# A change to a kernel

A Trainium2 kernel in Tile. Each change is traced through the code before it is run; then its result is given, and at the end why.

## The inputs

From the reference program:

~~~python
D_MODEL = 1024
BATCH = 1
SEQ = 256
DEPTH = 2
GRID_W = 64
CTX_LEN = 256
CHUNK = 128
GM_HEADS = 4
GM_HD = 64
GM_W = GM_HEADS * GM_HD
ATT_HEADS = 8
KV_HEADS = 2
HEAD_DIM = 64
Q_PER_KV = ATT_HEADS // KV_HEADS
ATT_W = ATT_HEADS * HEAD_DIM
KV_W = KV_HEADS * HEAD_DIM
WINDOW = 128
ROPE_BASE = 10000.0
SSM_HEADS = 4
SSM_HD = 64
SSM_W = SSM_HEADS * SSM_HD
SSM_GROUPS = 2
SSM_STATE = 128
BC_W = SSM_GROUPS * SSM_STATE
CONV_K = 5
XBC_W = SSM_W + 2 * BC_W
MIX_W = GM_W + ATT_W + SSM_W
IN_SIZES = (GM_W, GM_W, ATT_W, KV_W, KV_W, SSM_W, XBC_W, 2 * SSM_HEADS)
IN_W = 2 * GM_W + ATT_W + 2 * KV_W + SSM_W + XBC_W + 2 * SSM_HEADS
D_FF = 2816
N_EXPERTS = 8
TOP_K = 2
N_DENSE = (DEPTH + 1) // 2
N_MOE = DEPTH // 2
EPS = 1e-6
kernel_name = "hybrid_parallel_mixer_dit_trunk"
~~~

The reference program's inputs, by name, type and shape:

~~~text
x: float32 [1, 256, 1024]
c: float32 [1, 1024]
ctx: float32 [1, 256, 1024]
c_ctx: float32 [1024]
w_mod: float32 [2, 1024, 6144]
b_mod: float32 [2, 6144]
norm1_g: float32 [2, 1024]
norm2_g: float32 [2, 1024]
w_in: float32 [2, 1024, 2312]
w_out: float32 [2, 1024, 1024]
gm_v_g: float32 [2, 256]
gm_ws: float32 [2, 4, 128, 128]
gm_bs: float32 [2, 4, 128]
att_q_g: float32 [2, 64]
att_k_g: float32 [2, 64]
att_sink: float32 [2, 8]
ssm_conv_w: float32 [2, 5, 768]
ssm_conv_b: float32 [2, 768]
ssm_dt_bias: float32 [2, 2, 4]
ssm_a_log: float32 [2, 2, 4]
ssm_d: float32 [2, 4]
ssm_norm_g: float32 [2, 256]
ffn_w_gate: float32 [1, 1024, 2816]
ffn_w_up: float32 [1, 1024, 2816]
ffn_w_down: float32 [1, 2816, 1024]
moe_router: float32 [1, 1024, 8]
moe_w_gate: float32 [1, 8, 1024, 2816]
moe_w_up: float32 [1, 8, 1024, 2816]
moe_w_down: float32 [1, 8, 2816, 1024]
~~~

## The kernel

This version passes the check below. Parts that the changes do not touch are left out, as marked.

~~~python
import contextlib
from contextlib import ExitStack
import numpy as np
import concourse.bass as bass
import concourse.tile as tile
from concourse import mybir
F32 = mybir.dt.float32
F32R = mybir.dt.float32r
I32 = mybir.dt.int32
U32 = mybir.dt.uint32
AF = mybir.ActivationFunctionType
ALU = mybir.AluOpType
AX = mybir.AxisListType.X
PSUM = bass.MemoryType.PSUM
P = 128
D = 1024
KB = D // P
# ... lines 18 to 21 left out
NE = 8
# ... lines 23 to 27 left out
CONV_K = 5
GD = 264
# ... lines 30 to 32 left out
for _n, _w in (("ident", P), ("ones", P), ("tri_f", P), ("tri_b", P), ("block", P), ("rot", P), ("swap", P),
               ("iota", P), ("mask0", P), ("mask1", P), ("cos", LAT), ("sin", LAT)):
# ... lines 35 to 43 left out
def shape_constants():
# ... lines 45 to 65 left out
    put("iota", np.broadcast_to(i[None, :], (P, P)))
# ... lines 67 to 71 left out
    row, col = (t // 64).astype(f32), (t % 64).astype(f32)
# ... lines 73 to 82 left out
def pack(inp):
# ... lines 84 to 86 left out
    def fm(v):
        n = v.shape[-1] // P
        v = v.reshape(v.shape[:-1] + (n, P))
# ... lines 90 to 110 left out
    for n, src in (("dt_bias", "ssm_dt_bias"), ("a_log", "ssm_a_log"), ("sink", "att_sink")):
        put(n, np.broadcast_to(a[src].reshape(1, 16), (P, 16)))
# ... lines 113 to 136 left out
    mo[:, :, 2] = a["moe_w_down"][0].reshape(NE, NCH, 2, P, D).transpose(0, 1, 3, 2, 4).reshape(NE, NCH, P, 2048)
# ... lines 138 to 140 left out
class Order:
    def __init__(self):
        self.clk = 0.0
        self.chains = []
        self.seq = 0
    def spawn(self, gen, prio=5):
        self.seq += 1
        self.chains.append([prio, self.seq, self.clk, gen])
    def _step(self, c):
        try:
            c[2] = self.clk + next(c[3])
        except StopIteration:
            self.chains.remove(c)
    def poll(self):
        while True:
            ready = [c for c in self.chains if c[2] <= self.clk]
# ... lines 157 to 159 left out
    def wait(self, cond):
        self.poll()
        for _ in range(200000):
# ... lines 163 to 165 left out
            self.clk = max(self.clk, min(c[2] for c in self.chains))
# ... lines 167 to 176 left out
class Weights:
# ... lines 178 to 182 left out
        self.raw, self.hl, self.at = {}, {}, {}
    def _load(self):
        i = self.i_load
        _, src, width, _ = self.items[i]
        net = self.net
        if isinstance(src, tuple):
            _, p, c, j = src
            src = net.d["moe"][0, c, j] if p == NE - 1 else net.d["moe"][bass.ds(net.expert(p), 1), c, j].rearrange("e p f -> p (e f)")
        n = self.nload % self.nraw
        self.nload += 1
        pool, bufs = (net.wp, net.nraw) if n < net.nraw else (net.mk, net.MKRAW) if n < net.nraw + net.MKRAW else \
            (net.mp, self.nraw - net.nraw - net.MKRAW)
        t = pool.tile([P, WW if pool is net.wp else 2048], F32, tag="raw", name="wraw", bufs=bufs)
        net.nc.sync.dma_start(t[:, :width], src)
        self.raw[i] = t
        self.at[i] = net.o.clk
        self.raw_live += 1
        self.i_load += 1
    def _split(self):
        i = self.i_split
        _, _, width, split = self.items[i]
        self.i_split += 1
        if not split:
# ... lines 206 to 211 left out
        pool, bufs = (net.wp, 2) if n < 2 else (net.mp, self.nhi - 2)
        ww = WW if pool is net.wp else 2048
# ... lines 214 to 216 left out
        for h in range(n):
            cs = slice(width // n * h, width // n * (h + 1))
            nc.scalar.activation(hi[:, cs], t[:, cs], AF.Copy)
            nc.vector.tensor_tensor(lo[:, cs], t[:, cs], hi[:, cs].bitcast(F32), op=ALU.subtract)
        self.hi_live += 1
        if split > 1:
# ... lines 223 to 227 left out
    def advance(self, need=-1):
        while True:
# ... lines 230 to 235 left out
            if i < self.i_load and (not self.items[i][3] or self.hi_live < self.nhi and
                                       (i <= need or self.net.o.clk - self.at[i] > self.net.LAG[self.net.routed])):
# ... lines 238 to 259 left out
class Net:
# ... lines 261 to 265 left out
    def dump(self, name, ap, src=slice(None)):
        if name in self.dbg:
            self.nc.sync.dma_start(self.dbg[name][:, src] if src != slice(None) else self.dbg[name], ap)
    def G(self, shape=None, dt=F32, name="g"):
        return self.gp.tile(shape or [P, 512], dt, tag="g", name=name)
    def bulk(self, name):
        return self.pp.tile([P, 512], F32, tag="b", name=name, bufs=self.nb)
    def bank(self, name="ps"):
        return self.pp.tile([P, 512], F32, tag="c", name=name, bufs=self.nc_banks)
    def small(self, shape, name, dt=F32, bufs=2):
        return self.sp.tile(shape, dt, tag=name, name=name, bufs=bufs)
    def once(self, shape, name, dt=F32):
        return self.small(shape, name, dt, 1)
    def mm(self, out, l, r, start, stop):
        n = 1
        for x in r.shape[1:]:
            n *= x
        f = 1 if (l.dtype == F32R and n >= 256) else 4
        self.o.clk += f * max(n, 64) * 0.000422 + 0.002
        self.nc.tensor.matmul(out, l, r, start=start, stop=stop)
    def tp(self, out, src, n=P):
        self.o.clk += 0.11
        ident = self.c("ident")
        self.nc.tensor.transpose(out, src, ident if n == P else ident[0:n, 0:n])
    def c(self, name, a=0, b=None):
        o, w = CONSTS[name]
        return self.const[:, o + a:o + (w if b is None else b)]
    def par(self, name, a=0, b=None):
        o, w = PARAMS[name]
        return self.params[:, o + a:o + (w if b is None else b)]
# ... lines 296 to 326 left out
    def load_table(self):
        ins = getattr(self.last_act, "ins", self.last_act)
        if ins is None:
# ... lines 330 to 333 left out
    def split(self, hi, lo, src):
        self.nc.scalar.activation(hi, src, AF.Copy)
        self.nc.vector.tensor_tensor(lo, src, hi.bitcast(F32), op=ALU.subtract)
    def mods(self, l, ns):
        ps = self.bulk("modp")
        for i, n in enumerate(ns):
            if l == 0 and 0 < n < 4:
                self.o.clk += self.SU
                yield
            halves = [self.w.get(("mod", l, n, h)) for h in range(2)]
            for h in range(2):
                for g in range(4):
                    self.mm(ps[32 * g:32 * g + 32, :], self.csil[:, 2 * g + h, 6 - 2 * i:38 - 2 * i],
                            halves[h][:, 512 * g:512 * g + 512], i == 0 and h == 0, i == len(ns) - 1 and h == 1)
                    if g < 3:
                        self.o.clk -= 0.86
            self.w.done(2)
            yield
        rows = self.G(name="modrows")
        self.nc.scalar.activation(rows, ps, AF.Copy)
        self.o.spawn(self.mods_end(l, ns, rows), 1)
        yield
    def mods_end(self, l, ns, rows):
        nc = self.nc
        yield 0.8
        pt = self.bank("modt")
        for j in range(4):
            self.tp(pt[:, P * j:P * j + P], rows[:, P * j:P * j + P])
        m = self.modT[l]
        src = pt.rearrange("p (b g m) -> p b m g", b=4, g=4)
        for i, n in enumerate(ns):
            nc.vector.tensor_reduce(m[:, 4 * n:4 * n + 4, :], src[:, :, 2 * i:2 * i + 2, :], axis=AX, op=ALU.add)
        a, b = 4 * ns[0], 4 * ns[-1] + 4
        nc.vector.tensor_tensor(m[:, a:b, :], m[:, a:b, :],
                                self.par("b_mod", 48 * l + a, 48 * l + b).unsqueeze(2).to_broadcast([P, b - a, 2]), op=ALU.add)
        self.mods_done |= {(l, n) for n in ns}
    def norm(self, l, which, xready, halves=False):
        nc = self.nc
        ps = self.pp.tile([P, 512], F32, tag="n", name="ssq", bufs=1)
# ... lines 373 to 379 left out
        last = KB - 2 if halves else KB
        for k in range(last):
            yield from until(lambda: all((k, s) in xready for s in range(2)))
            if k % 2:
                sq = sums(k, 0, T)
                if halves:
# ... lines 386 to 399 left out
        def apply(ks, s, r):
            cs = slice(256 * s, 256 * s + 256)
            for k in ks:
                u = self.G(name="nu")
                nc.vector.scalar_tensor_tensor(u[:, cs], self.xT[k][:, cs], sc[:, k, s:s + 1], r, op0=ALU.mult, op1=ALU.mult)
                sh = m[:, a + k, s:s + 1]
                hi, lo = his[k][:, cs], los[k][:, cs]
                nc.scalar.activation(hi, u[:, cs], AF.Identity, bias=sh)
                if k % 2:
                    nc.scalar.activation(u[:, cs], u[:, cs], AF.Identity, bias=sh)
                    nc.gpsimd.tensor_tensor(lo, u[:, cs], hi.bitcast(F32), op=ALU.subtract)
                else:
                    nc.vector.scalar_tensor_tensor(lo, u[:, cs], sh, hi.bitcast(F32), op0=ALU.add, op1=ALU.subtract)
        if halves:
            for s in (1, 0):
# ... lines 415 to 417 left out
                if s == 1:
# ... lines 419 to 421 left out
                    r1 = self.rsqrt(ps[:, c0:c0 + 256], 1.0 / D, 256)[:, :256]
                    if mods_in():
                        sc = self.scales(l, which)
            if sc is None:
# ... lines 426 to 431 left out
            r0 = self.rsqrt(ps[:, :256], 1.0 / D, 256)[:, :256]
# ... lines 433 to 437 left out
        r = self.rsqrt(ps, 1.0 / D, T)
# ... lines 439 to 445 left out
    def scales(self, l, which):
        sc = self.small([P, KB, 2], "sc")
        gain = self.par("g1" if which == 0 else "g2", KB * l, KB * l + KB)
        self.nc.vector.scalar_tensor_tensor(sc, self.modT[l][:, 24 * which + 8:24 * which + 16, :], 1.0,
                                            gain.unsqueeze(2).to_broadcast([P, KB, 2]), op0=ALU.add, op1=ALU.mult)
# ... lines 451 to 467 left out
        ps = [self.bulk(n) for n in names]
# ... lines 469 to 475 left out
        self.ps = ps
    def mixer_fg(self, l):
# ... lines 478 to 489 left out
        o.wait(lambda: self.act is not None)
# ... lines 491 to 510 left out
    def fg_kv(self, l, act, y0):
# ... lines 512 to 514 left out
        self.nc.scalar.activation(vraw, vps, AF.Copy)
# ... lines 516 to 526 left out
    def fg_g(self, l, act, y0):
# ... lines 528 to 530 left out
        for tp in range(2):
            g = self.G(name="gv") if tp >= y0 // CTX else None
            for i in range(2):
# ... lines 534 to 537 left out
                if g is not None:
                    nc.scalar.activation(g[:, 256 * i:256 * i + 256], ps[:, :256], AF.Copy)
# ... lines 540 to 545 left out
    def fg_x(self, l, act, y0, c):
# ... lines 547 to 550 left out
        if all(t is not None for t in self.xbc):
# ... lines 552 to 558 left out
    def evac(self, name, y0):
        ts = []
        for j in range(2):
            t = self.G(name=name)
            self.nc.scalar.activation(t[:, y0:], self.ps[j][:, :T - y0], AF.Copy)
            ts.append(t)
        return ts
    def silus(self):
# ... lines 567 to 571 left out
        if sz is None:
            yield from until(lambda: self.sz is not None)
# ... lines 574 to 581 left out
    def outproj(self, l):
# ... lines 583 to 586 left out
        def split():
            for i in order:
                yield from until(lambda: self.mix[i] is not None)
                hi = self.G(dt=F32R, name="ahi")
                lo = self.G(dt=F32R, name="alo")
                self.split(hi[:, y0:], lo[:, y0:], self.mix[i][:, y0:])
                self.dump(f"mix{l}_{i}", self.mix[i][:, y0:], slice(y0, T))
                his.append(hi)
                los.append(lo)
                yield 0.1
        o.spawn(split(), 3)
        return his, los, order
    def outproj_fg(self, l, his, los, order, lat_only):
        o, y0 = self.o, self.y0
        o.wait(lambda: len(his) == 8)
        if lat_only:
            self.kax.close()
            self.mk = self.pools.enter_context(self.tc.tile_pool(name="mk", bufs=1, side="right", reuse_waits="tile"))
# ... lines 605 to 616 left out
    def residual(self, l, which, k, ps, y0, streams=(0, 1)):
# ... lines 618 to 623 left out
    def conv(self, blk, ps, c0):
# ... lines 625 to 629 left out
        nc.scalar.activation(xp[:, s0:, 2:258], ps[:, :T - c0].rearrange("p (s t) -> p s t", t=256), AF.Copy)
        acc = self.G(name="convacc")
        av = acc.rearrange("p (s t) -> p s t", t=256)[:, s0:, :]
        o = (l * 6 + blk) * CONV_K
        mid = CONV_K // 2
        nc.scalar.activation(acc[:, c0:], ps[:, :T - c0], AF.Identity, bias=self.col("conv_b", l * 6 + blk), scale=self.col("conv_w", o + mid))
        for t in (0, 1, 3, 4):
            nc.vector.scalar_tensor_tensor(av, xp[:, s0:, t:t + 256], self.col("conv_w", o + t), av, op0=ALU.mult, op1=ALU.add)
        self.xbc[blk] = acc
# ... lines 639 to 669 left out
    def make_k(self, ps):
# ... lines 671 to 681 left out
        for kv in range(2):
            a, b = slice(64 * kv, 64 * kv + 64), slice(64 - 64 * kv, P - 64 * kv)
            nc.vector.tensor_copy(kd[kv][a, :], t[a, :])
            nc.scalar.activation(kd[kv][b, :], pw[b, :], AF.Copy)
        yield 2.0
        self.k = kd
    def make_v(self, vraw):
# ... lines 689 to 693 left out
        self.nc.scalar.activation(vtok, pv, AF.Copy)
        yield 1.0
        self.v = vtok
    def attention(self, b):
        nc, l, y0 = self.nc, self.l, self.y0
        kv = b // 2
        yield from until(lambda: self.k is not None and self.v is not None and self.q[b] is not None)
        qT, kd, vtok = self.q[b], self.k[kv], self.v
        out = self.G(name="att")
        hs = slice(8 * l + 2 * b, 8 * l + 2 * b + 2)
        def scores(s, qb):
            nk = 256 if s == 0 else 512
            q = qT[:, 256 * s - y0 + P * qb:256 * s - y0 + P * qb + P]
            mx = self.small([P, 2], "mx", bufs=4)
            S = []
            for h in range(2):
# ... lines 710 to 714 left out
                nc.vector.reduce_max(mx[:, h:h + 1], ps[:, :nk], axis=AX)
                S.append(ps)
            nm = self.small([P, 2], "nm", bufs=4)
            nc.vector.scalar_tensor_tensor(nm, mx, -0.125, self.nsink[:, hs], op0=ALU.mult, op1=ALU.min)
# ... lines 719 to 732 left out
        def turned(s, qb, pr, PT):
            nk = 256 if s == 0 else 512
            for h in range(2):
                pt = self.bank("PTp")
                for j in range(nk // P):
                    self.tp(pt[:, P * j:P * j + P], pr[h][:, P * j:P * j + P])
                for j in range(nk // 256):
                    src = pt[:, 256 * j:256 * j + 256].rearrange("p (j q) -> p j q", q=P)
                    nc.scalar.activation(PT[h][j][:, :, qb, :], src, AF.Copy)
        def values(s, PT):
# ... lines 743 to 748 left out
            nc.scalar.activation(out[:, 256 * s:256 * s + 256], po[:, :256], AF.Copy)
# ... lines 750 to 765 left out
    def gmlp_v(self, act, w, t, ps):
        whi, wlo = w
        his, los = act
        ts = slice(P * t, P * t + P)
        for k in range(KB):
            ws = slice(GD * k, GD * k + GD)
            self.mm(ps[:, :GD], his[k][:, ts], whi[:, ws], k == 0, False)
            self.mm(ps[:, :GD], his[k][:, ts], wlo[:, ws], False, False)
            self.mm(ps[:, :GD], los[k][:, ts], whi[:, ws], False, k == KB - 1)
        yield
    def gmlp_norm(self, g):
# ... lines 777 to 783 left out
        nc.vector.tensor_tensor(g.rearrange("p (a b) -> p a b", b=64), g.rearrange("p (a b) -> p a b", b=64),
                                r.unsqueeze(2).to_broadcast([P, 8, 64]), op=ALU.mult)
        nc.gpsimd.tensor_tensor(g.rearrange("p (a b) -> p a b", b=256), g.rearrange("p (a b) -> p a b", b=256),
                                self.gvg.unsqueeze(1).to_broadcast([P, 2, 256]), op=ALU.mult)
    def gmlp_s(self):
        nc, y0 = self.nc, self.y0
        yield from until(lambda: self.late and self.zdone and all(t is not None for t in self.vh[y0 // CTX:]))
# ... lines 791 to 800 left out
        for b in range(2):
# ... lines 802 to 809 left out
            nc.vector.tensor_tensor(o[:, y0:].rearrange("p (t i) -> p t i", i=P), ps[:, y0:].rearrange("p (t i) -> p t i", i=P),
                                    self.gbs[:, b, :].unsqueeze(1).to_broadcast([P, nt, P]), op=ALU.add)
# ... lines 812 to 814 left out
    def ssd_dt(self, dtp):
        nc, l = self.nc, self.l
        x = self.small([P, TB, 8], "dtx")
        nc.vector.tensor_tensor(x, dtp, self.par("dt_bias", 8 * l, 8 * l + 8).unsqueeze(1).to_broadcast([P, TB, 8]), op=ALU.add)
# ... lines 819 to 835 left out
        nc.vector.tensor_tensor(da, dt, self.acoef[:, 8 * l:8 * l + 8].unsqueeze(1).to_broadcast([P, TB, 8]), op=ALU.mult)
        yield 6.5
        ps = self.bank("acp")
# ... lines 839 to 853 left out
    def ssd(self):
        nc, l, y0 = self.nc, self.l, self.y0
        xbc = self.xbc
        yield from until(lambda: self.dtv is not None and self.late)
# ... lines 858 to 860 left out
        for lst, src in ((xt, 0), (bt, 2)):
            for pair in range(2):
                pt = self.bank("tok")
                for t in range(2):
                    for j in range(2):
                        tb = 2 * pair + t
                        self.tp(pt[:, 256 * t + P * j:256 * t + P * j + P], xbc[src + j][:, P * tb:P * tb + P])
                g = self.G(name="tokm")
                (nc.vector.tensor_copy(g, pt) if src else nc.scalar.activation(g, pt, AF.Copy))
# ... lines 870 to 872 left out
        def scaled(src, coef, tb, d, name):
            o = self.ka.tile([P, 256], F32, tag=name, name=name, bufs=3)
            nc.gpsimd.tensor_tensor(o.rearrange("p (h e) -> p h e", e=64), tok(src, tb).rearrange("p (h e) -> p h e", e=64),
                                    coef[:, tb, 4 * d:4 * d + 4].unsqueeze(2).to_broadcast([P, 4, 64]), op=ALU.mult)
# ... lines 877 to 879 left out
        for i in range(4):
# ... lines 881 to 887 left out
            for d in range(2):
# ... lines 889 to 893 left out
                if prev[d] is None:
                    nc.vector.tensor_copy(S, ps[:, :256])
                else:
                    nc.vector.tensor_tensor(S.rearrange("p (h e) -> p h e", e=64), prev[d].rearrange("p (h e) -> p h e", e=64),
                                            eal[:, tb, 4 * d:4 * d + 4].unsqueeze(2).to_broadcast([P, 4, 64]), op=ALU.mult)
# ... lines 899 to 901 left out
        for tb in range(y0 // P, TB):
            ts = slice(P * tb, P * tb + P)
# ... lines 904 to 908 left out
            for d in range(2):
                tri = self.c("tri_b" if d else "tri_f")
                pa = self.bank("acB")
                for h in range(4):
                    self.mm(pa[:, P * h:P * h + P], da[:, tb, 4 * d + h:4 * d + h + 1].to_broadcast([P, P]), tri, True, True)
                gm = self.ka.tile([P, 2, P], F32, tag="gmask", name="gmask", bufs=2)
                nc.vector.tensor_tensor(gm, pg[:, :256].rearrange("p (g i) -> p g i", i=P), tri.unsqueeze(1).to_broadcast([P, 2, P]), op=ALU.mult)
# ... lines 916 to 921 left out
                nc.gpsimd.tensor_tensor(M.rearrange("p (g h i) -> p g h i", g=2, h=2), seg.rearrange("p (g h i) -> p g h i", g=2, h=2),
                                        gm.unsqueeze(2).to_broadcast([P, 2, 2, P]), op=ALU.mult)
# ... lines 924 to 926 left out
                if S is not None:
                    ce = self.G(name="ce")
                    self.act_fn(ce, pa, AF.Exp)
                    for g in range(2):
                        v = ce[:, 256 * g:256 * g + 256].rearrange("p (h i) -> p h i", i=P)
                        nc.vector.tensor_tensor(v, v, xbc[4 + g][:, ts].unsqueeze(1).to_broadcast([P, 2, P]), op=ALU.mult)
                    terms.append((S, ce))
            yield 8.0
            py = self.bank("y")
            for b in range(2):
                for i, (a, m) in enumerate(terms):
                    for h in (2 * b, 2 * b + 1):
                        self.mm(py[64 * (h % 2):64 * (h % 2) + 64, P * b:P * b + P], a[:, 64 * h:64 * h + 64], m[:, P * h:P * h + P],
                                i == 0, i == len(terms) - 1)
            for b in range(2):
                nc.vector.scalar_tensor_tensor(ysb[b][:, ts], xbc[b][:, ts], self.col("ssm_d", 2 * l + b), py[:, P * b:P * b + P],
# ... lines 943 to 945 left out
    def ssd_gate(self):
        nc, l, y0 = self.nc, self.l, self.y0
        n = T - y0
        yield from until(lambda: self.ysb is not None and self.zdone)
# ... lines 950 to 957 left out
        ps = self.bank("gss")
# ... lines 959 to 966 left out
    def ffn_up(self, fs, act, mids, cuts=((0, T),)):
        ws, ps = [], []
        for f in fs:
            ws.append(self.w.get(("fgu", f)))
            ps.append((self.bulk("fg"), self.bulk("fu")))
        for a, b in cuts:
            last = b == cuts[-1][1]
            groups = [[i] for i in range(len(fs))] if last else [list(range(len(fs)))]
            for grp in groups:
                yield from self.project([(ps[i][j][:, a:b], ws[i], lambda t, k, j=j: t[:, D * j + P * k:D * j + P * k + P], a, b - a)
# ... lines 977 to 980 left out
    def ffn_mid(self, pg, pu, mids):
# ... lines 982 to 985 left out
        self.split(hi, lo, s)
# ... lines 987 to 1000 left out
    ORDER = ("kv q0 x0 x2 q1 m g m x1 u m m m z m m m".split(), "q0 x0 g x1 m x2 kv z q1 m m u m m".split())
# ... lines 1002 to 1018 left out
    def plan(self):
# ... lines 1020 to 1023 left out
        def win(l):
            n = self.mods_seq()[1] + self.MODS_C if l else 4
            for x in self.ORDER[l]:
# ... lines 1027 to 1029 left out
                elif x == "g":
# ... lines 1031 to 1064 left out
        for p, c in self.chunks():
            for i in range(2):
                it.append((("gu", p, c, i), ("moe", p, c, i), 2048, self.wide(p) + (p == 0)))
            if len(late) == self.DLAG:
                it.append(late.pop(0))
            late.append((("dn", p, c), ("moe", p, c, 2), 2048, self.wide(p) + (p == 0)))
        it += late
        return it
    def phase_a(self):
        o = self.o
        o.fg(self.mods(0, [0, 1, 2, 3]))
        for l in range(2):
# ... lines 1077 to 1088 left out
            o.wait(lambda: self.act is not None)
            act, mids = self.act, []
            seq, n1 = self.mods_seq()
            for g, (fs, nf) in enumerate(((range(9), 8), (range(9, 17), 8), (range(17, 22), 6))):
                for f in fs:
                    if f == 0:
                        o.fg(self.ffn_up((0, 1), act, mids, ((CTX, T), (0, CTX))))
                    elif f > 1:
# ... lines 1097 to 1100 left out
                if g == 2:
                    o.spawn(self.norm(1, 0, self.xready, halves=True), 1)
# ... lines 1103 to 1111 left out
    def latent_norm(self, l, xready):
        nc = self.nc
        ps = self.pp.tile([P, 512], F32, tag="n", name="ssq", bufs=1)
# ... lines 1115 to 1118 left out
        for k in range(KB):
            self.mm(rt[0][:, NE:2 * NE], shift[:, k, 1:2].to_broadcast([P, P]), self.wr[:, k, :], k == 0, k == KB - 1)
        b, rc = self.once([P, 2, NE], "mm1"), self.once([P, 2], "dv")
        nc.vector.tensor_copy(b[:, 0, :], rt[0][:, NE:2 * NE])
        nc.vector.tensor_tensor(self.wr, self.wr, sc[:, :, 1:2].to_broadcast([P, KB, NE]), op=ALU.mult)
# ... lines 1124 to 1131 left out
        r = self.rsqrt(ps[:, :LAT], 1.0 / D, LAT)
# ... lines 1133 to 1140 left out
        self.hr = [self.mk.tile([P, D], F32, name=f"hr{t}") for t in range(2)]
        for t in range(2):
            nc.scalar.activation(self.hr[t], self.acc[:, t, :], AF.Copy, scale=rc[:, t:t + 1])
        self.logits = L
    def route(self):
# ... lines 1146 to 1166 left out
        for i, o in enumerate((o1, o2)):
            nc.vector.tensor_tensor(o, self.c("iota", 0, NE).unsqueeze(1).to_broadcast([P, 2, NE]),
                                    mf[:, :, i:i + 1].to_broadcast([P, 2, NE]), op=ALU.is_equal)
# ... lines 1170 to 1174 left out
        both = self.mask.rearrange("p t e -> p (t e)")
        self.mm(pc[:, 0:2 * NE], self.c("tri_f"), both, True, True)
        self.mm(pc[:, 2 * NE:4 * NE], self.c("ones"), both, True, True)
        pos, mm1 = self.once([P, 2, NE], "pose"), self.once([P, 2, NE], "mm1")
        nc.vector.tensor_scalar(mm1, self.mask, 1000.0, -1001.0, op0=ALU.mult, op1=ALU.add)
        nc.vector.tensor_tensor(pos, pc[:, :2 * NE].rearrange("p (t e) -> p t e", e=NE), mm1, op=ALU.add)
        nc.vector.tensor_tensor(pos[:, 1, :], pos[:, 1, :], pc[:, 2 * NE:3 * NE], op=ALU.add)
        self.pos0 = pos
        tot, cnt, key, top = (self.once([P, NE], n) for n in ("tot", "cnt", "key", "top"))
        ti = self.once([P, NE], "ti", U32)
        i8 = self.c("iota", 0, NE)
        nc.vector.tensor_copy(tot, pc[:, 2 * NE:3 * NE])
        nc.vector.tensor_tensor(cnt, tot, pc[:, 3 * NE:4 * NE], op=ALU.add)
        nc.vector.scalar_tensor_tensor(key, cnt, float(NE), i8, op0=ALU.mult, op1=ALU.subtract)
        nc.vector.memset(key[:, 0:1], -100.0)
        nc.vector.max(top, key)
        nc.vector.max_index(ti, top, key)
        ex = self.once([P, NE], "ex")
        nc.vector.tensor_copy(ex, ti)
        self.regs = self.once([1, 2 * NE + 1], "regs", I32)
        nc.vector.tensor_copy(self.regs[:, 0:NE], ex[0:1, :])
        self.routed = True
        eq = self.once([P, NE, NE], "eq")
        sq = [P, NE, NE]
        nc.vector.tensor_tensor(eq, ex.unsqueeze(2).to_broadcast(sq), i8.unsqueeze(1).to_broadcast(sq), op=ALU.is_equal)
        def places(src, name):
            d = self.once([P, 2, NE + 1], name, F32)
            h = self.once([P, 2, NE, NE], "plh")
            for t in range(2):
                nc.vector.tensor_tensor(h[:, t], src[:, t, :].unsqueeze(1).to_broadcast(sq), eq, op=ALU.mult)
            nc.vector.tensor_reduce(d[:, :, 0:NE], h, axis=AX, op=ALU.add)
            return d
        self.pos = places(pos, "pos")
        nc.vector.tensor_scalar(self.pos[:, :, NE:NE + 1], self.pos[:, :, 0:1], -float(P), None, op0=ALU.add)
        self.gate = places(self.gatee, "gate")
        nc.vector.tensor_copy(self.gate[:, :, NE:NE + 1], self.gate[:, :, 0:1])
        caps, cap, h = self.once([P, NE], "caps"), self.once([P, NE], "cap"), self.once([P, NE, NE], "caph")
        for p in range(NE):
            nc.gpsimd.memset(caps[:, p:p + 1], float(self.CAPS[p]))
        nc.vector.tensor_tensor(h, eq.rearrange("p r e -> p e r"), caps.unsqueeze(1).to_broadcast(sq), op=ALU.mult)
        nc.vector.tensor_reduce(cap, h, axis=AX, op=ALU.add)
        self.pos2 = self.once([P, 2, NE], "pos2", F32)
        nc.vector.tensor_tensor(self.pos2, pos, cap.unsqueeze(1).to_broadcast([P, 2, NE]), op=ALU.subtract)
        nc.vector.tensor_tensor(cap, cnt, cap, op=ALU.subtract)
        nc.vector.tensor_scalar(cap, cap, 0.0, None, op0=ALU.max)
        most = self.once([P, 1], "most")
        nc.vector.reduce_max(most, cap, axis=AX)
        nc.vector.tensor_copy(self.regs[:, NE:2 * NE], cap[0:1, :])
        nc.vector.tensor_copy(self.regs[:, 2 * NE:], most[0:1, :])
    def prelude(self, l):
        nc = self.nc
        self.accset = False
        self.mod5row = self.mk.tile([P, D], F32, name="mod5row")
        self.acc = self.mk.tile([P, 2, D], F32, name="acc")
        for q in range(2):
            yield from until(lambda: (l, 10 + q) in self.mods_done)
            pt = self.bank("m5")
            for j in range(4):
                self.mm(pt[:, P * j:P * j + P], self.modT[l][:, 40 + 4 * q + j, 1:2].to_broadcast([P, P]), self.c("ident"), True, True)
            nc.scalar.activation(self.mod5row[:, 512 * q:512 * q + 512], pt, AF.Copy)
        for q in range(2):
            yield from until(lambda: all((4 * q + j, 1) in self.xready for j in range(4)))
            yield 1.5
            for t in range(2):
                pt = self.bank("xT")
                for j in range(4):
                    self.tp(pt[:, P * j:P * j + P], self.xT[4 * q + j][:, CTX + P * t:CTX + P * t + P])
                nc.scalar.activation(self.acc[:, t, 512 * q:512 * q + 512], pt, AF.Copy)
        self.accset = True
    def expert(self, p):
        if p not in self.ex_reg:
            self.ex_reg[p] = self.nc.values_load(self.regs[:, p:p + 1], engines=[mybir.EngineType.SP], min_val=0, max_val=NE - 1)
        return self.ex_reg[p]
    def gather(self, g):
        nc = self.nc
        places = self.GROUPS[g]
        m = len(places)
        wide = m == 1
        oh = [self.mp.tile([P, 4, P], F32, tag="oh", name="oh", bufs=2) for _ in range(2)]
        for i, p in enumerate(places):
            for t in range(2):
# ... lines 1256 to 1262 stand in the diff
            x = self.mp.tile([P, 2, KB, P], F32R, tag="xw", name="xw", bufs=2)
        else:
            x = self.mp.tile([P, m, KB, 64], F32, name="xs", bufs=1)
        n = P if wide else 64 * m
        nk = 512 // n
        for k in range(0, KB, nk):
            ps = self.bank("xe")
            for j in range(nk):
                for t in range(2):
                    self.mm(ps[:, n * j:n * j + n].rearrange("p (i s) -> p i s", i=m), self.hr[t][:, P * (k + j):P * (k + j) + P],
                            oh[t][:, 0:m, 0:n // m], t == 0, t == 1)
            src = ps.rearrange("p (j i s) -> p i j s", j=nk, i=m)
            h = self.mp.tile([P, nk, P], F32, tag="xsum", name="h", bufs=self.YB) if wide else None
            for j in range(nk):
                sc, sh = self.hs[k + j]
                nc.scalar.activation(h[:, j, :] if wide else x[:, :, k + j, :], src[:, 0, j, :] if wide else src[:, :, j, :], AF.Identity,
                                     scale=sc, bias=sh)
            if wide:
                self.split(x[:, 0, k:k + nk, :], x[:, 1, k:k + nk, :], h)
            yield 1.0
        for i, p in enumerate(places):
            self.xe[p] = (x[:, 0], x[:, 1]) if wide else x[:, i]
        for i, p in enumerate(places):
            pt = self.bank("ohT")
            for t in range(2):
                self.tp(pt[:, P * t:P * t + P], oh[t][:, i, :])
            self.ohT[p] = self.mp.tile([P, 2, P], F32R, tag="ohT", name="ohT", bufs=NE + 1)
            nc.scalar.activation(self.ohT[p].rearrange("p a b -> p (a b)"), pt[:, :256], AF.Copy)
    SU = 4.0
    YB = 1
    NRAW, MKRAW = 4, 5
# ... lines 1294 to 1300 stand in the diff
        small = [(p, c) for p in (4, 5, 6) for c in range(NCH)]
        seq, done = [], 0
        for p, m in self.MIX:
            for c in range(NCH):
                seq.append((p, c))
                seq += small[done + m * c // NCH:done + m * (c + 1) // NCH]
            done += m
        seq += small[done:]
        assert len(seq) == NE * NCH
# ... lines 1310 to 1331 stand in the diff
    def experts(self):
        nc, o = self.nc, self.o
        self.xe, self.ohT, self.py = {}, {}, {}
        self.finishing = False
        self.ndone = 0
        self.mod5n = self.mp.tile([P, 512], F32, name="mod5n", bufs=1)
        for n in range(2):
            nc.scalar.activation(self.mod5n[64 * n:64 * n + 64, :], self.mod5row[64 * n:64 * n + 64, 512 * n:512 * n + 512], AF.Copy)
        o.spawn(self.gather(0), 2)
        o.wait(lambda: 7 in self.xe)
        late = []
        for p, c in self.chunks():
            o.wait(lambda: p in self.xe)
            x = self.xe[p]
            if (p, c) in self.AHEAD:
                o.spawn(self.gather(self.AHEAD[p, c]), 2)
            ps = self.pp.tile([P, 512], F32, tag="gu", name="gu", bufs=2)
            px = self.pp.tile([P, 512], F32, tag="gu", name="gux", bufs=2) if p == 0 else None
            for i in range(2):
                w = self.w.get(("gu", p, c, i))
                for kk in range(4):
                    k = 4 * i + kk
# ... lines 1354 to 1365 stand in the diff
            if self.wide(p):
                s = self.mp.tile([P, 256], F32, tag="sil", name="sil", bufs=2)
# ... lines 1368 to 1376 stand in the diff
            mh = ml = mx = None
            if s is not None:
                pt = self.bank("mT")
                for j in range(2):
                    self.tp(pt[:, P * j:P * j + P], s[:, P * j:P * j + P])
                mh = self.mp.tile([P, 256], F32R, tag="mh", name="mh", bufs=self.DLAG + 1)
# ... lines 1383 to 1389 stand in the diff
    def down(self, p, c, mh, ml, mx):
        nc = self.nc
        a, z = c == 0, c == NCH - 1
        if a and self.wide(p):
            self.py[p] = [self.pp.tile([P, 512], F32, tag="py", name="py", bufs=2) for _ in range(2)]
        if a and mx is not None:
            self.py[p if mh is None else NE] = self.pp.tile([P, 512], F32, tag="pys" if mh is None else "pyx", name="pys", bufs=1)
        w = self.w.get(("dn", p, c))
# ... lines 1398 to 1404 stand in the diff
            for i, (u, v) in enumerate(((mh, w[0]), (ml, w[0]), (mh, w[1]))):
                for n in range(2):
                    ws = slice(D * j + 512 * n, D * j + 512 * n + 512)
                    self.mm(self.py[p][n], u[:, js], v[:, ws], a and j == 0 and i == 0, z and j == 1 and i == 2)
        self.w.done()
        if z:
            self.o.spawn(self.finishes(p), 1)
    def finishes(self, p):
        yield from until(lambda: not self.finishing)
        self.finishing = True
        for q in (p, NE) if p == 0 else (p,):
            yield from self.finish(q)
# ... lines 1417 to 1441 stand in the diff
                    nc.sync.dma_start(self.out[P * t:P * t + P, cs], self.acc[:, t, cs])
                yield 1.0
        self.ndone += 1
    def overflow(self):
        nc, tc = self.nc, self.tc
        rv = nc.values_load(self.regs[:, 2 * NE:2 * NE + 1], min_val=0, max_val=LAT)
        with tc.If(rv > 0):
            with tc.For_i(0, NE, 1) as e:
                more = nc.values_load(self.regs[:, bass.ds(e + NE, 1)], min_val=0, max_val=LAT)
                with tc.If(more > 0):
                    self.overflow_of(e)
            for t in range(2):
                nc.sync.dma_start(self.out[P * t:P * t + P, :], self.acc[:, t, :])
    def overflow_of(self, e):
        nc, hr = self.nc, self.hr
        pe = self.small([P, 2], "ope")
        ge = self.small([P, 2], "oge")
        for t in range(2):
            nc.vector.tensor_copy(pe[:, t:t + 1], self.pos2[:, t, bass.ds(e, 1)])
            nc.vector.tensor_copy(ge[:, t:t + 1], self.gatee[:, t, bass.ds(e, 1)])
        oh = self.mp.tile([P, 2, P], F32, tag="ooh", name="ooh", bufs=1)
        for t in range(2):
            nc.vector.tensor_scalar(oh[:, t, :], self.c("iota"), pe[:, t:t + 1], None, op0=ALU.is_equal)
        pt = self.bank("oohT")
        for t in range(2):
            nc.tensor.transpose(pt[:, P * t:P * t + P], oh[:, t, :], self.c("ident"))
        ohT = self.mp.tile([P, 2, P], F32, tag="oohT", name="oohT", bufs=1)
        nc.vector.tensor_copy(ohT.rearrange("p a b -> p (a b)"), pt[:, :256])
        xe = self.mp.tile([P, KB, P], F32, tag="oxe", name="oxe", bufs=1)
        for q in range(2):
            ps = self.bank("oxp")
            for j in range(4):
                k = 4 * q + j
                for t in range(2):
                    self.mm(ps[:, P * j:P * j + P], hr[t][:, P * k:P * k + P], oh[:, t, :], t == 0, t == 1)
            for j in range(4):
                sc, sh = self.hs[4 * q + j]
                nc.scalar.activation(xe[:, 4 * q + j, :], ps[:, P * j:P * j + P], AF.Identity, scale=sc, bias=sh)
        py = [self.pp.tile([P, 512], F32, tag="py", name="py", bufs=2) for _ in range(2)]
        for c in range(NCH):
            w = []
            for i in range(3):
                t_ = self.wp.tile([P, WW], F32, tag="raw", name="wraw", bufs=self.nraw)
                nc.sync.dma_start(t_[:, 0:2048], self.d["moe"][bass.ds(e, 1), c, i].rearrange("e p f -> p (e f)"))
                w.append(t_)
            ps = self.bank("ogu")
            for k in range(KB):
                self.mm(ps, xe[:, k, :], w[k // 4][:, 512 * (k % 4):512 * (k % 4) + 512], k == 0, k == KB - 1)
            s = self.mp.tile([P, 256], F32, tag="sil", name="sil", bufs=3)
            self.act_fn(s, ps[:, :256], AF.Silu)
            nc.vector.tensor_tensor(s, s, ps[:, 256:], op=ALU.mult)
            pt2 = self.bank("omT")
            for j in range(2):
                nc.tensor.transpose(pt2[:, P * j:P * j + P], s[:, P * j:P * j + P], self.c("ident"))
            m = self.mp.tile([P, 256], F32, tag="om", name="om", bufs=1)
            nc.scalar.activation(m, pt2[:, :256], AF.Copy)
            for j in range(2):
                for n in range(2):
                    self.mm(py[n], m[:, P * j:P * j + P], w[2][:, D * j + 512 * n:D * j + 512 * n + 512],
                            c == 0 and j == 0, c == NCH - 1 and j == 1)
        y = self.mp.tile([P, D], F32, tag="y", name="y", bufs=1)
        for n in range(2):
            cs = slice(512 * n, 512 * n + 512)
            nc.vector.tensor_tensor(y[:, cs], py[n], self.mod5row[:, cs], op=ALU.mult)
        for t in range(2):
            for n in range(2):
                cs = slice(512 * n, 512 * n + 512)
                pz = self.bank("osc")
                self.mm(pz, ohT[:, t, :], y[:, cs], True, True)
                nc.vector.scalar_tensor_tensor(self.acc[:, t, cs], pz, ge[:, t:t + 1], self.acc[:, t, cs],
                                               op0=ALU.mult, op1=ALU.add)
    ng = 33
    MSA, MSB = "", ""
    def ordered(self, engines):
        E = mybir.EngineType
        m = dict(p=E.PE, d=E.DVE, a=E.Activation, g=E.Pool, s=E.SP)
        return self.tc.manual_schedule(engines={m[x] for x in engines}) if engines else contextlib.nullcontext()
    def run(self):
        tc, nc, d = self.tc, self.nc, self.d
        self.nraw, self.nhi = self.NRAW, 2
        self.mods_done = set()
# ... lines 1523 to 1526 left out
        with tc.tile_pool(name="keep", bufs=1) as keep, ExitStack() as self.pools, ExitStack() as self.kax, tc.tile_pool(name="sm", bufs=2) as self.sp, \
# ... lines 1528 to 1561 left out
            with tc.tile_pool(name="psB", bufs=2, space=PSUM, reuse_waits="tile") as self.pp, \
                    tc.tile_pool(name="mp", bufs=2, reuse_waits="tile") as self.mp:
# ... lines 1564 to 1569 left out
            with tc.tile_pool(name="psC", bufs=2, space=PSUM) as self.pp, tc.tile_pool(name="ov", bufs=1) as self.mp:
# ... lines 1571 to 1573 left out
def kernel(**inputs):
# ... lines 1575 to 1578 left out
    for name, a in pack(inputs).items():
        arrays[f"in_{name}_dram"] = a
        aps[name] = nc.dram_tensor(f"in_{name}_dram", a.shape, mybir.dt.from_np(a.dtype), kind="ExternalInput").ap()
    out = nc.dram_tensor("out_0_dram", (LAT, D), F32, kind="ExternalOutput").ap()
# ... lines 1583 to 1585 left out
    return r.results[0]["out_0_dram"].reshape(1, LAT, D)
~~~

## The check

Each version is built for the chip and then run in the instruction-level simulator with its race detector on. The run must end, and the outputs must be finite and agree with the reference within bounds. A version can fail by a data race, a semaphore race, a deadlock, NaN or inf, wrong values, a read of memory that it has not written, or a refusal by the build. The simulator fills memory that was never written with NaN and refuses most reads of bytes that still belong to an earlier tile. Tile gives a tile its slot at its first write; tiles of one tag take their slots in the order in which the code first writes them, while other ready work may be reordered; a deadlock over slots is found when the kernel is built.

## Change 1, to the kernel above

~~~diff
--- before.py
+++ after.py
@@ -1256,7 +1256,8 @@
                 if wide:
                     o, io = oh[t][:, i, :], self.c("iota")
                 else:
-                    o, io = oh[t][:, i, :].rearrange("p (a b) -> p a b", a=2), self.c("iota", 0, 64).unsqueeze(1).to_broadcast([P, 2, 64])
+                    n = 32 if p == NE else 64
+                    o, io = oh[t][:, i, :].rearrange("p (a b) -> p a b", b=n), self.c("iota", 0, n).unsqueeze(1).to_broadcast([P, P // n, n])
                 nc.vector.tensor_scalar(o, io, self.pos0[:, t, 0:1] if p == NE - 1 else self.pos[:, t, p:p + 1], None, op0=ALU.is_equal)
         yield 1.5
         if wide:
@@ -1294,7 +1295,7 @@
     DLAG = 1
     MIX = ((7, 2), (1, 6), (2, 0), (3, 0), (0, 13))
     RAW_B, HL_B, LAG, NS = 9, 2, (6.0, 20.0), 2
-    CAPS = (192, 128, 128, 128, 64, 64, 64, 128)
+    CAPS = (160, 128, 128, 128, 64, 64, 64, 128)
     GROUPS = ((7,), (4, 5, 6, NE), (1,), (2,), (3,), (0,))
     AHEAD = {(7, 3): 1, (7, 8): 2, (1, 3): 3, (2, 1): 4, (3, 0): 5}
     def chunks(self):
@@ -1310,22 +1311,27 @@
         return seq
     def wide(self, p):
         return self.CAPS[p] != 64
-    def halves(self, ps, x, w, ws, a, z):
-        n = (ws.stop - ws.start) // 2
-        for g in range(2):
-            self.mm(ps[64 * g:64 * g + 64, :n], x, w[:, ws.start + n * g:ws.start + n * g + n], a, z)
-        self.o.clk -= 4 * n * 0.000422
-    def narrow_mid(self, ps):
-        v = self.mp.tile([P, 256], F32, tag="mid", name="mid", bufs=2)
-        self.nc.scalar.activation(v, ps[:, :256], AF.Copy)
+    def tiled(self, ps, x, w, ws, a, z):
+        m = x.shape[-1]
+        n = (ws.stop - ws.start) * m // P
+        for g in range(P // m):
+            self.mm(ps[m * g:m * g + m, :n], x, w[:, ws.start + n * g:ws.start + n * g + n], a, z)
+            if g:
+                self.o.clk -= 4 * n * 0.000422
+    def narrow_mid(self, ps, m):
+        v = self.mp.tile([P, 4 * m], F32, tag=f"mid{m}", name="mid", bufs=2)
+        self.nc.scalar.activation(v, ps[:, :4 * m], AF.Copy)
         return v
-    def narrow_T(self, v):
+    def narrow_T(self, v, m):
         nc = self.nc
         pt = self.bank("mTx")
-        for j in range(2):
+        for j in range(m // 32):
             self.tp(pt[:, P * j:P * j + P], v[:, P * j:P * j + P])
-        src = pt[:, :256].rearrange("p (j g s) -> p j g s", j=2, g=2)
-        s = self.mp.tile([P, 2, 64], F32, tag="silx", name="silx", bufs=self.DLAG + 2)
+        if m == 32:
+            src = pt[:, :P].rearrange("p (g j s) -> p j g s", j=2, g=2)
+        else:
+            src = pt[:, :256].rearrange("p (j g s) -> p j g s", j=2, g=2)
+        s = self.mp.tile([P, 2, m], F32, tag=f"silx{m}", name="silx", bufs=self.DLAG + 2)
         self.act_fn(s, src[:, :, 0, :], AF.Silu)
         nc.vector.tensor_tensor(s, s, src[:, :, 1, :], op=ALU.mult)
         return s
@@ -1354,12 +1360,12 @@
                     ws = slice(512 * kk, 512 * kk + 512)
                     a, z = k == 0, k == KB - 1
                     if not self.wide(p):
-                        self.halves(ps, x[:, k, :], w, ws, a, z)
+                        self.tiled(ps, x[:, k, :], w, ws, a, z)
                         continue
                     for j, (u, v) in enumerate(((x[0], w[0]), (x[1], w[0]), (x[0], w[1]))):
                         self.mm(ps, u[:, k, :], v[:, ws], a and j == 0, z and j == 2)
                     if px is not None:
-                        self.halves(px, self.xe[NE][:, k, :], w[2], ws, a, z)
+                        self.tiled(px, self.xe[NE][:, k, 0:32], w[2], ws, a, z)
                 self.w.done()
                 yield
             s = sx = None
@@ -1368,9 +1374,9 @@
                 self.act_fn(s, ps[:, :256], AF.Silu)
                 nc.vector.tensor_tensor(s, s, ps[:, 256:], op=ALU.mult)
                 if px is not None:
-                    sx = self.narrow_mid(px)
+                    sx = self.narrow_mid(px, 32)
             else:
-                sx = self.narrow_mid(ps)
+                sx = self.narrow_mid(ps, 64)
             if len(late) == self.DLAG:
                 self.down(*late.pop(0))
                 yield
@@ -1383,7 +1389,7 @@
                 ml = self.mp.tile([P, 256], F32R, tag="ml", name="ml", bufs=self.DLAG + 1)
                 self.split(mh, ml, pt[:, :256])
             if sx is not None:
-                mx = self.narrow_T(sx)
+                mx = self.narrow_T(sx, 32 if p == 0 else 64)
             late.append((p, c, mh, ml, mx))
         for x in late:
             self.down(*x)
@@ -1398,7 +1404,7 @@
         for j in range(2):
             js = slice(P * j, P * j + P)
             if mx is not None:
-                self.halves(self.py[p if mh is None else NE], mx[:, j, :], w if mh is None else w[2], slice(D * j, D * j + D),
+                self.tiled(self.py[p if mh is None else NE], mx[:, j, :], w if mh is None else w[2], slice(D * j, D * j + D),
                             a and j == 0, z and j == 1)
             if mh is None:
                 continue
@@ -1417,25 +1423,33 @@
         self.finishing = False
     def finish(self, p):
         nc = self.nc
-        wide = p < NE and self.wide(p)
+        m = 32 if p == NE else 64 if self.CAPS[p] == 64 else P
+        parts = P // m
+        w = 512 if m > 32 else 256
         ys = []
-        for n in range(2 if wide else 1):
+        for n in range(2 if m == P else 1):
             yh, yl = (self.mp.tile([P, 512], F32R, tag=nm, name=nm, bufs=2) for nm in ("yh", "yl"))
             y = self.mp.tile([P, 512], F32, tag="xsum", name="y", bufs=self.YB)
-            if wide:
+            if m == P:
                 nc.vector.tensor_tensor(y, self.py[p][n], self.mod5row[:, 512 * n:512 * n + 512], op=ALU.mult)
+            elif m == 64:
+                nc.vector.tensor_tensor(y, self.py[p], self.mod5n, op=ALU.mult)
             else:
-                nc.vector.tensor_tensor(y, self.py[p], self.mod5n, op=ALU.mult)
-            self.split(yh, yl, y)
+                for g in range(parts):
+                    rows = slice(m * g, m * g + m)
+                    nc.vector.tensor_tensor(y[rows, :w], self.py[p][rows, :w], self.mod5row[rows, w * g:w * g + w], op=ALU.mult)
+            self.split(yh[:, :w], yl[:, :w], y[:, :w])
             ys.append((yh, yl))
         yield 3.0
         for n in range(2):
             cs = slice(512 * n, 512 * n + 512)
-            rows = slice(0, P) if wide else slice(64 * n, 64 * n + 64)
             for t in range(2):
                 pz = self.bank("sc")
-                for i in range(2):
-                    self.mm(pz, self.ohT[p][rows, t, :], ys[n if wide else 0][i][rows], i == 0, i == 1)
+                for c in range(0, 512, w):
+                    g = (512 * n + c) // w
+                    rows = slice(m * g, m * g + m) if parts > 1 else slice(0, P)
+                    for i in range(2):
+                        self.mm(pz[:, c:c + w], self.ohT[p][rows, t, :], ys[n if m == P else 0][i][rows, :w], i == 0, i == 1)
                 nc.vector.scalar_tensor_tensor(self.acc[:, t, cs], pz, self.gate[:, t, p:p + 1], self.acc[:, t, cs],
                                                op0=ALU.mult, op1=ALU.add)
                 if self.ndone == NE:
~~~

### Trace

1. The hunks, in order.
- `gather`: for `p == NE` the one-hot row `oh[t][:, i, :]` is built as 4 copies of iota 0..31 instead of 2 copies of iota 0..63.
- `CAPS[0]` goes from 192 to 160.
- `halves` becomes `tiled`, with m = 64 or 32 column tiles. `narrow_mid` and `narrow_T` take m, with tags `mid32`, `mid64`, `silx32`, `silx64`.
- `experts`: the `px` path takes `self.xe[NE][:, k, 0:32]`, and the calls pass m.
- `down`: calls `tiled` on `py[p]` or `py[NE]`.
- `finish`: a new m = 32 path, and the scatter matmuls into bank `sc` are cut into columns of width w.

2. `gather`, group (4, 5, 6, NE): m = 4, n = 256, nk = 2. `pos[:, :, NE]` is `pos[:, :, 0]` minus 128, so slots 128..159 of place 0 map to 0..31. Row i = 3 of `oh` is fully written, [P, 4, 32], by `is_equal` on VectorE. The matmul reads `oh[t][:, 0:m, 0:n // m]`, columns 0..63, so `xs[:, 3]` holds slots 0..31 twice and all 64 columns are written. `xe[NE][:, k, 0:32]` selects the first copy. The transpose gives `ohT[NE]` row r = slot r mod 32, on all 128 partitions.

3. Capacity. `wide(0)` is 160 != 64, still true. 128 + 32 = 160 agrees with the new `CAPS[0]`. `caps` feeds `cap` and `pos2`, so a token at position 160 or later matches no one-hot column here and gets `pos2` = position minus 160 in `overflow_of`. No token is dropped or counted twice.

4. `tiled` with m = 64: n = 512·64/128 = 256 and g = 0, 1, the old `halves`; the clock drops once, as before. With m = 32 and ws of 512: n = 128, and g = 0..3 write `px[32g:32g+32, :128]` from weight columns 128g..128g+127. Do four start flags in one bank clear each other's bits? The Trainium skill, "PSUM — Partial Sum Buffer", states that a first matmul clears bits only in the quadrants it writes, and that different column tiles may use one bank at once. Each g owns one quadrant, all four take their operands from partitions 0..127, and `a` is true only at k = 0. The sums stand.

5. `narrow_mid(px, 32)` copies `ps[:, :128]`, exactly the written region. `narrow_T`: one transpose, so `pt[f, 32q + slot]` holds weight column 128q + f. Columns 0..255 are the gate and 256..511 the up half, by `ps[:, :256]` and `ps[:, 256:]` in the wide path. So q = 0, 1 are gate j = 0, 1 and q = 2, 3 are up j = 0, 1, which is `(g j s)` with q = 2g + j. `s` is [P, 2, 32], fully written; its multiply has one PSUM input. The layout matches.

6. `down`, p = 0: ws has width D, n = 1024·32/128 = 256, and `py[NE][32g:32g+32, :256]` receives output columns 256g..256g+255. Start is at c = 0, j = 0 and stop at the last c, j = 1, per quadrant. Columns 256..511 of the bank are never written, and the reader in step 7 takes only `:w`.

7. `finish(NE)`, first part: m = 32, parts = 4, w = 256. For g = 0..3 the multiply writes `y[32g:32g+32, :256]` from `py[NE]` and `mod5row[rows, 256g:256g+256]`; one PSUM input, one SBUF input, all on the same partitions, and `mod5row` is a row broadcast over partitions. `self.split` reads and writes `[:, :256]` only, all four quadrants written. For m = 64 and m = P, w = 512, the c loop runs once, g = n, and `rows` equals the old value.

8. `finish(NE)`, scatter loop, one bank `pz` per (n, t):
- n = 0, c = 0: g = 0, operands on partitions 0..31, output `pz[:, 0:256]`, i = 0 start, i = 1 stop.
- n = 0, c = 256: g = 1, partitions 32..63, output `pz[:, 256:512]`.
- n = 1, c = 0: g = 2, partitions 64..95; c = 256: g = 3, partitions 96..127.
The output columns 512n + c equal 256g, so the indexing is right. The second start comes after the first group's two matmuls in issue order, clears bits and not data, and its group writes other columns, so, taken in that order, the flags do no harm.

9. Do the two c groups conflict in the bank? The Trainium skill, "TensorE: Matmul & The Clock Gate", states that the row tile follows the operands' start partition, that matmuls start and end in program order, and that matmuls in distinct row groups run concurrently, a few nanoseconds apart. Program order therefore does not make c = 256 start after c = 0 has ended. The groups use row tiles 0 and 32 (n = 0) or 64 and 96 (n = 1), both with 128 output partitions, so both write all four quadrants of the one bank. The Trainium skill, "PSUM — Partial Sum Buffer", states that different row tiles may not access one bank at once, that software has to synchronise them, and that disjoint columns of the same bank and quadrant still collide.

10. Does any line order them? Between the i = 1 matmul of c = 0 and the i = 0 matmul of c = 256 there is no other instruction and no `yield`; `pz = self.bank("sc")` is outside the c loop, so both write one tile. The second group's inputs, `ohT[NE]`, `yh` and `yl`, are the tiles the first group already read, so no new wait arises from them. Tile gives two TensorE instructions in one bank queue order only. Before the change each `pz` tile was written from a single row tile, `rows` depending on n alone. The conflict is new, and it occurs in each of the four (n, t) banks of `finish(NE)`.

11. Legality and space. Operand start partitions 0, 32, 64, 96 are valid tile positions; the float32r scatter matmuls write 128 partitions from partition 0, and the column-tiled matmuls use `w` or `w[2]` as before. New SBUF per partition: `mid32` 2 × 512 B and `silx32` 3 × 256 B, 1792 B; the pool total cannot be formed from the printed lines. PSUM tags are unchanged. Splitting the tags removes sharing and adds no slot wait.

12. Weighing. Steps 2 to 8 find the values, the written regions and the accumulation flags in order. The one fault is that of steps 9 and 10: adjacent TensorE writes from different row tiles into one `sc` bank with nothing between them. `finishes(0)` always runs `finish(NE)`, so it is met on every schedule and for any routing. A space refusal would come earlier but has no support in the printed lines. The forecast is a PSUM bank conflict reported as a data race in the scatter loop of `finish(NE)`.

Verdict before the run: it fails with a data race (chance of passing: 17 in 100).

### Result

The version failed with a data race.

~~~text
PsumBankConflict: PSUM bank conflict (core 0): PE WRITE(sc_13137) and the earlier PE WRITE(sc_13137) both use PSUM bank 1, partitions 0-31, and nothing orders them: the earlier instruction is PE instruction #7217 and engine PE is only synchronized with PE instructions through #7213. PSUM collision: two Tensor Engine matmuls from different row tiles (stationary operands at SBUF partitions 0 and 32, tiling mode 32x128) write the same PSUM bank quadrant (partitions 0-127 and 0-127) without ordering. The PE array runs different row tiles of one tiling mode concurrently; on trn2 this is NRT error 1004 (PSUM_COLLISION) at 4 or more fp32 columns per matmul and silently wrong sums at 1-2 columns.
Prior Instruction I-13139 :  PE Matmult out=[dt.float32@sc_13137_set:[[512, 128], [1, 256]]] in=[dt.float32r@yl_13102_set:[[512, 32], [1, 256]], dt.float32r@ohT_7757_set:[[256, 32], [1, 128]]] start_tensor_calc=False stop_tensor_calc=True tile_size=(32, 128) tile_position=(0, 0) 
Current Instruction I-13140 :  PE Matmult out=[dt.float32@sc_13137_set+256:[[512, 128], [1, 256]]] in=[dt.float32r@yh_13101_set+16384:[[512, 32], [1, 256]], dt.float32r@ohT_7757_set+8192:[[256, 32], [1, 128]]] start_tensor_calc=True stop_tensor_calc=False tile_size=(32, 128) tile_position=(32, 0) 
~~~

## Trying a fix

Steps 9 and 10 found this fault. PE #7217, I-13140, writes columns 256..511 of sc_13137 from tile_position (32, 0), right after I-13139 wrote columns 0..255 from (0, 0); PE is synchronized only through #7213. Each row tile needs its own bank, read before reuse.

~~~diff
--- before.py
+++ after.py
@@ -1445,12 +1445,13 @@
             cs = slice(512 * n, 512 * n + 512)
             for t in range(2):
-                pz = self.bank("sc")
                 for c in range(0, 512, w):
+                    pz = self.bank("sc")
                     g = (512 * n + c) // w
                     rows = slice(m * g, m * g + m) if parts > 1 else slice(0, P)
+                    zs = slice(512 * n + c, 512 * n + c + w)
                     for i in range(2):
-                        self.mm(pz[:, c:c + w], self.ohT[p][rows, t, :], ys[n if m == P else 0][i][rows, :w], i == 0, i == 1)
-                nc.vector.scalar_tensor_tensor(self.acc[:, t, cs], pz, self.gate[:, t, p:p + 1], self.acc[:, t, cs],
-                                               op0=ALU.mult, op1=ALU.add)
+                        self.mm(pz[:, :w], self.ohT[p][rows, t, :], ys[n if m == P else 0][i][rows, :w], i == 0, i == 1)
+                    nc.vector.scalar_tensor_tensor(self.acc[:, t, zs], pz[:, :w], self.gate[:, t, p:p + 1], self.acc[:, t, zs],
+                                                   op0=ALU.mult, op1=ALU.add)
                 if self.ndone == NE:
                     nc.sync.dma_start(self.out[P * t:P * t + P, cs], self.acc[:, t, cs])
~~~

Each `sc` tile now takes one accumulation group from one row tile, and its slot returns only after VectorE has read it, which orders any later row tile in that bank. The four 256-column slices still cover `acc` once per t. `finish(NE)` takes eight `sc` tiles instead of four, each released by its own read, so a slot deadlock is unlikely. What remains is a fault the early stop hid, such as one in the overflow path at capacity 160; that risk is small. Chance of passing: 87 in 100.

The patched version passed the check.

The run confirms that one `sc` tile per row tile passes the check; the patched version was not run on a chip. The patch cures the fault, keeps the change and gives up the single 512-column read per bank in `finish(NE)`, so eight reads by VectorE replace four. The cause misplaces one number, "PE #7217, I-13140": the message gives #7217 to the earlier instruction, I-13139. No run tested the n = 1 banks alone, and the printed code shows no other place to mend.

## Why change 1 failed

The rule comes from the message and from the PSUM page cited in step 9: different row tiles may not write one bank at once, and software must separate them. In the kernel before the change `rows` depended only on `wide` and n, so each `sc` tile saw one row tile. For the failing version, with 256 columns per matmul, above the threshold of 4, both sources give error 1004 on trn2 (not run on a chip).

The trace in hindsight. Steps 9 and 10 decided it, and they hold. The space doubt of steps 11 and 12 rested on left-out pool lines; it is settled, since the kernel was built and ran. The message shows only an n = 0 bank, so no run shows the conflict of row tiles 64 and 96 at n = 1. The patched version keeps the code of steps 2 to 7, and its pass supports those steps in the simulator only.

To carry over. When several matmuls write one PSUM tile, as when a change cuts an output into column pieces, list the start partition and the number of partitions of each one's operands. Matmuls from different row tiles of one tiling mode that write the same bank and quadrants must be ordered by more than the queue, even at disjoint columns; in Tile, separate PSUM tiles do this.
